# A change to a kernel

A Trainium2 kernel in Tile. Each change is traced through the code before it is run; then its result is given, and at the end why.

## The inputs

From the reference program:

~~~python
D_MODEL = 1024
BATCH = 1
SEQ = 512
DEPTH = 2
N_EVEN = (DEPTH + 1) // 2
N_ODD = DEPTH // 2
D_A = D_MODEL // 2
A_CONV = 3
D_B = D_MODEL // 2
POOL_WINDOWS = (2, 4, 8, 16)
POOL_GROUPS = len(POOL_WINDOWS)
POOL_GC = D_B // POOL_GROUPS
EV_IN = 3 * D_A + D_B
EV_MIX = D_A + D_B
D_C = D_MODEL // 2
HEAD_DIM = 64
H_C = D_C // HEAD_DIM
Q_BLOCK = 128
D_D = D_MODEL // 2
D_CONV = 31
OD_IN = 3 * D_C + H_C + 2 * D_D
OD_MIX = D_C + D_D
D_FF = int(math.ceil((8 * D_MODEL / 3) / 256) * 256)
ALPHA = (2.0 * DEPTH) ** 0.25
BETA = (8.0 * DEPTH) ** -0.25
LN_EPS = 1e-5
kernel_name = "hybrid_shortconv_pool_fox_conformer_deepnorm"
_drawn_inputs = setup_inputs
def setup_inputs(seed: int = 0) -> dict:
    key = jax.random.key(seed)
    ks = jax.random.split(key, 24)
    f32 = jnp.float32
    nrm = lambda k, shape, s: jax.random.normal(k, shape, f32) * s
    x = jax.random.normal(ks[0], (BATCH, SEQ, D_MODEL), f32)
    ev_w_in = nrm(ks[1], (N_EVEN, D_MODEL, EV_IN), D_MODEL ** -0.5)
    ev_conv_w = nrm(ks[2], (N_EVEN, A_CONV, D_A), A_CONV ** -0.5)
    ev_pool_w = nrm(ks[3], (N_EVEN, POOL_GROUPS, POOL_GC, POOL_GC), POOL_GC ** -0.5)
    ev_pool_scale = 1.0 + nrm(ks[4], (N_EVEN, D_B), 0.1)
    ev_w_out = nrm(ks[5], (N_EVEN, EV_MIX, D_MODEL), EV_MIX ** -0.5 * BETA)
    col_scale = jnp.ones((OD_IN,), f32).at[2 * D_C:3 * D_C].set(BETA)
    od_w_in = nrm(ks[6], (N_ODD, D_MODEL, OD_IN), D_MODEL ** -0.5) * col_scale
    od_forget_b = jax.random.uniform(ks[7], (N_ODD, H_C), f32, 1.0, 4.0)
    od_dw_w = nrm(ks[8], (N_ODD, D_CONV, D_D), D_CONV ** -0.5)
    od_dw_b = nrm(ks[9], (N_ODD, D_D), 0.02)
    od_cn_g = 1.0 + nrm(ks[10], (N_ODD, D_D), 0.05)
    od_cn_b = nrm(ks[11], (N_ODD, D_D), 0.02)
    od_w_out = nrm(ks[12], (N_ODD, OD_MIX, D_MODEL), OD_MIX ** -0.5 * BETA)
    ln_mix_g = 1.0 + nrm(ks[13], (DEPTH, D_MODEL), 0.05)
    ln_mix_b = nrm(ks[14], (DEPTH, D_MODEL), 0.02)
    ln_ffn_g = 1.0 + nrm(ks[15], (DEPTH, D_MODEL), 0.05)
    ln_ffn_b = nrm(ks[16], (DEPTH, D_MODEL), 0.02)
    ffn_w_in = nrm(ks[17], (DEPTH, D_MODEL, 2 * D_FF), D_MODEL ** -0.5)
    ffn_w_out = nrm(ks[18], (DEPTH, D_FF, D_MODEL), D_FF ** -0.5 * BETA)
    return {"x": x, "ev_w_in": ev_w_in, "ev_conv_w": ev_conv_w, "ev_pool_w": ev_pool_w,
            "ev_pool_scale": ev_pool_scale, "ev_w_out": ev_w_out, "od_w_in": od_w_in,
            "od_forget_b": od_forget_b, "od_dw_w": od_dw_w, "od_dw_b": od_dw_b,
            "od_cn_g": od_cn_g, "od_cn_b": od_cn_b, "od_w_out": od_w_out,
            "ln_mix_g": ln_mix_g, "ln_mix_b": ln_mix_b, "ln_ffn_g": ln_ffn_g,
            "ln_ffn_b": ln_ffn_b, "ffn_w_in": ffn_w_in, "ffn_w_out": ffn_w_out}
def setup_inputs(seed=0):
    import zlib
    import numpy as np
    out = dict(_drawn_inputs(seed))
    spreads = {}
    factors = {'od_forget_b': 176.4, 'od_dw_b': 8.0, 'od_cn_g': 5.919, 'od_cn_b': 22.564}
    for name, (base, spread) in spreads.items():
        noise = np.random.default_rng([zlib.crc32(name.encode()), seed]).standard_normal(out[name].shape)
        drawn = base * np.exp(spread * noise) if base else spread * noise
        out[name] = __import__('jax').numpy.asarray(drawn.astype(out[name].dtype))
    for name, factor in factors.items():
        out[name] = (out[name] * factor).astype(out[name].dtype)
    return out
~~~

## The kernel

This version passes the check below. Parts that the changes do not touch are left out, as marked.

~~~python
import itertools
import math
from contextlib import ExitStack
import concourse.bass as bass
import concourse.tile as tile
from concourse import mybir
from concourse.masks import make_identity
from concourse._compat import with_exitstack
F32 = mybir.dt.float32
F32R = mybir.dt.float32r
BF16 = mybir.dt.bfloat16
AF = mybir.ActivationFunctionType
ALU = mybir.AluOpType
PSUM = bass.MemoryType.PSUM
P = 128
S = 512
NT = S // P
D = 1024
KD = D // P
DFF = 2816
NF = DFF // P
DH = 512
HD = 64
NH = 8
KCONV = 31
ALPHA = 4.0 ** 0.25
EPS = 1e-5
NEG = -1e30
WPAD = 104
CP = 900
WARM = 6
START = "x0 x1 w0G x2 x3 w1G"
SPLIT = [(0, 256), (256, 512)]
FIRST = 2
PLAIN = 4
PART = 12
SHIFT = 16
DFIRST = 2
DG = 1
XA = 2
XG = (3, 8)
FPOS = 3
GT = (0, 31, 0, 4)
PRE = "C Q0 A0 Q1 V00 V01 A1 V10 V11"
SEQ = "S0 F0 T0 S1 S2 F1 F2 W T1 F3"
CS = [(4, 0), (4, 6), (5, 0), (5, 6)]
CW = [(6, 1), (6, 3), (6, 7), (6, 9)]
ZV = "VVAA"
LAST = "-- 00 01 10 11 20 21 --"
PIECES = [(896, 1024), (0, 512), (512, 896)]
@with_exitstack
def trunk(ctx, tc, x, ev_w_in, ev_conv_w, ev_pool_w, ev_pool_scale, ev_w_out, od_w_in,
          od_forget_b, od_dw_w, od_dw_b, od_cn_g, od_cn_b, od_w_out,
          ln_mix_g, ln_mix_b, ln_ffn_g, ln_ffn_b, ffn_w_in, ffn_w_out, out):
    nc = tc.nc
    pool = lambda name, bufs=1, **kw: ctx.enter_context(tc.tile_pool(name=name, bufs=bufs, **kw))
    const = pool("const")
    res = pool("res")
    rawp = pool("raw", 3)
    wtp = pool("wt", 8)
    wk = pool("wk", 2)
    banks = pool("banks", 1, space=PSUM)
    BANKS = dict(fl=2, sc=2, py=1, cv=1, tp=2)
    turn = itertools.cycle(("fl", "fl", "sc", "sc", "py", "cv"))
    def psum(tag=None):
        tag = tag or next(turn)
        return banks.tile([P, 512], F32, tag=tag, name=tag, bufs=BANKS[tag])
    def tpsum():
        return psum("tp")
    f32 = lambda ap: ap.bitcast(F32)
    def split(hi, lo, src, eng=None):
        nc.scalar.activation(hi, src, AF.Copy)
        (eng or nc.vector).tensor_tensor(lo, src, f32(hi), op=ALU.subtract)
    def mm3(acc, lh, ll, rh, rl, start, stop):
        nc.tensor.matmul(acc, lh, rh, start=start, stop=False)
        nc.tensor.matmul(acc, lh, rl, start=False, stop=False)
        nc.tensor.matmul(acc, ll, rh, start=False, stop=stop)
    def load_split(src, shape, eng=None, where=None):
        where = where or [dict(pool_=wtp, tag="wt", bufs=8)] * 2
        raw = rawp.tile([P] + shape, F32, tag="raw", name="raw")
        nc.sync.dma_start(raw, src)
        hi, lo = (w["pool_"].tile(w.get("shape", [P] + shape), F32R, tag=w["tag"], name="w", bufs=w["bufs"])
                  for w in where)
        if "shape" in where[0]:
            hi, lo = (w[:, :1024].rearrange("p (a b) -> p a b", b=shape[1]) for w in (hi, lo))
        split(hi, lo, raw, eng)
        return hi, lo
    def load_cols(w, c0, **kw):
        return load_split(w[:, c0:c0 + P].rearrange("(k p) c -> p k c", p=P), [KD, P], **kw)
    def load_rows(w, kp, c0, **kw):
        return load_split(w[kp * 256:(kp + 1) * 256, c0:c0 + 512].rearrange("(k p) c -> p k c", p=P),
                          [2, 512], **kw)
    wk.tile([P, WPAD], F32, tag="pad", name="wpad", bufs=1)
    xs = [res.tile([P, D], F32, tag=f"x{t}", name=f"x{t}") for t in range(NT)]
    xh = res.tile([P, KD, S], F32R, tag="xh", name="xh")
    xl = res.tile([P, KD, S], F32R, tag="xl", name="xl")
    ident = const.tile([P, P], F32, tag="ident", name="ident")
    make_identity(nc, ident)
    warm = const.tile([P, 2], F32, tag="warm", name="warm")
    nc.vector.memset(warm, 0.0)
    nc.scalar.activation(warm[:, 1:2], warm[:, 0:1], AF.Copy)
    warmup = psum("cv")
    for _ in range(WARM):
        nc.tensor.matmul(warmup[:, :P], ident, ident, start=True, stop=True)
    def transpose_x(t, gbt=None, tags=("tp", "tp")):
        for half in range(2):
            tp = psum(tags[half])
            for j in range(4):
                k = half * 4 + j
                nc.tensor.transpose(tp[:, j * P:(j + 1) * P], xs[t][:, k * P:(k + 1) * P], ident)
            src = tp
            if gbt is not None:
                src = wk.tile([P, S], F32, tag="sg", name="xt")
                for j in range(4):
                    k = half * 4 + j
                    blk = slice(j * P, (j + 1) * P)
                    if j < XA:
                        nc.scalar.activation(src[:, blk], tp[:, blk], AF.Identity,
                                             scale=gbt[:, 0, k:k + 1], bias=gbt[:, 1, k:k + 1])
                    else:
                        nc.vector.tensor_scalar(src[:, blk], tp[:, blk], gbt[:, 0, k:k + 1], gbt[:, 1, k:k + 1],
                                                op0=ALU.mult, op1=ALU.add)
            dst = (slice(None), slice(half * 4, half * 4 + 4), slice(t * P, (t + 1) * P))
            split(xh[dst], xl[dst], src.rearrange("p (j q) -> p j q", q=P))
    def project(accs, ws, ranges):
        for a, b in ranges:
            for acc, (wh, wl) in zip(accs, ws):
                for k in range(KD):
                    mm3(acc[:, a:b], wh[:, k, :], wl[:, k, :], xh[:, k, a:b], xl[:, k, a:b],
                        k == 0, k == KD - 1)
    ALL = [(0, S)]
    EDGE = [(0, 3 * P), (3 * P, S)]
    neghalf = const.tile([P, 1], F32, tag="neghalf", name="neghalf")
    nc.gpsimd.memset(neghalf, -0.5)
    def rstd_of(mv):
        rs = wk.tile([P, 2], F32, tag="rs", name="rs", bufs=4)
        nc.vector.tensor_scalar(rs[:, 0:1], mv[:, 1:2], EPS, None, op0=ALU.add)
        nc.gpsimd.tensor_tensor(rs[:, 1:2], rs[:, 0:1], neghalf, op=ALU.pow)
        return rs[:, 1:2]
    def residual(t, cols, acc, st, alpha=ALPHA):
        xc = xs[t][:, cols]
        if alpha == 1.0:
            nc.vector.tensor_tensor(xc, xc, acc, op=ALU.add)
        else:
            nc.vector.scalar_tensor_tensor(xc, xc, alpha, acc, op0=ALU.mult, op1=ALU.add)
        if st is not None:
            nc.vector.bn_stats(st, xc)
    lnt = const.tile([P, 3, 2, KD], F32, tag="lnt", name="lnt")
    def ln_params():
        rows = wk.tile([6 * KD, S], F32, tag="sg", name="rows")[:, :P]
        for i, (g, b) in enumerate(((ln_mix_g[0], ln_mix_b[0]), (ln_ffn_g[0], ln_ffn_b[0]),
                                    (ln_mix_g[1], ln_mix_b[1]))):
            for n, v in enumerate((g, b)):
                nc.sync.dma_start(rows[(2 * i + n) * KD:(2 * i + n + 1) * KD, :], v.rearrange("(k p) -> k p", p=P))
        tp = tpsum()
        nc.tensor.transpose(tp[:, :6 * KD], rows, ident[:6 * KD, :6 * KD])
        nc.vector.tensor_copy(lnt, tp[:, :6 * KD].rearrange("p (i n k) -> p i n k", i=3, n=2))
    def affine_steps(g, b, eng):
        gb = [wtp.tile([P, D], F32, tag="wt", name="gb") for _ in range(2)]
        for dst, v in zip(gb, (g, b)):
            nc.sync.dma_start(dst, v.partition_broadcast(P))
        return [lambda t=t, cs=slice(c * 512, (c + 1) * 512), v=v, op=op:
                eng.tensor_tensor(xs[t][:, cs], xs[t][:, cs], v[:, cs], op=op)
                for t in range(NT) for c in range(2) for v, op in zip(gb, (ALU.mult, ALU.add))]
    def late_affine(g, b, eng):
        steps = affine_steps(g, b, eng)
        with tc.high_priority(offset=-CP):
            for step in steps:
                step()
    def norm(t, st, gb, ln):
        mv = wk.tile([P, 2], F32, tag="mv", name="mv", bufs=4)
        nc.vector.bn_aggr(mv, st)
        rs = rstd_of(mv)
        if ln < 3:
            for c in range(2):
                xc = xs[t][:, c * 512:(c + 1) * 512]
                nc.vector.tensor_scalar(xc, xc, mv[:, 0:1], rs, op0=ALU.subtract, op1=ALU.mult)
            transpose_x(t, lnt[:, ln])
            return
        rows = slice(t * P, (t + 1) * P)
        for a, b in PIECES:
            xc, g, b_ = xs[t][:, a:b], gb[0][:, a:b], gb[1][:, a:b]
            if b == D:
                nb = wk.tile([P, 1], F32, tag="nb", name="nb")
                nc.vector.tensor_scalar(nb, mv[:, 0:1], rs, -1.0, op0=ALU.mult, op1=ALU.mult)
                nc.scalar.activation(xc, xc, AF.Identity, scale=rs, bias=nb)
                nc.gpsimd.tensor_tensor(xc, xc, g, op=ALU.mult)
                nc.gpsimd.tensor_tensor(xc, xc, b_, op=ALU.add)
                nc.scalar.dma_start(out[0, rows, a:b], xc)
            else:
                nc.vector.scalar_tensor_tensor(xc, xc, mv[:, 0:1], g, op0=ALU.subtract, op1=ALU.mult)
                nc.vector.scalar_tensor_tensor(xc, xc, rs, b_, op0=ALU.mult, op1=ALU.add)
                nc.sync.dma_start(out[0, rows, a:b], xc)
    class OutProj:
        def __init__(self, w, order, lhs, resident, resident_pool=lambda kp: None, eng=None, alpha=ALPHA):
            self.w, self.order, self.lhs, self.resident = w, order, lhs, resident
            self.resident_pool, self.eng, self.alpha = resident_pool, eng, alpha
            self.sts = [wk.tile([P, 3, 6], F32, tag="st", name="st", bufs=5) for _ in range(NT)]
            self.accs = {}
            self.ws = {}
        def load(self, kp, c, where=None):
            return load_rows(self.w, kp, c, eng=self.eng, where=where)
        def step(self, t, i, ws, part=None):
            q = slice(t * P, (t + 1) * P)
            for acc, cols in self.accs[t] if part is None else [self.accs[t][part]]:
                for kk in range(2):
                    lh, ll = self.lhs(2 * self.order[i] + kk)
                    mm3(acc, lh[:, q], ll[:, q], ws[0][:, kk, cols], ws[1][:, kk, cols],
                        i == 0 and kk == 0, i == len(self.order) - 1 and kk == 1)
        def first(self, i, tokens=range(NT)):
            if i not in self.ws:
                self.ws[i] = self.load(self.order[i], 0)
            for t in tokens:
                if i == 0:
                    self.accs[t] = [(psum("fl" if t < 2 else "sc"), slice(0, 512))]
                self.step(t, i, self.ws[i])
            if NT - 1 in tokens:
                del self.ws[i]
        def second(self, gb, ln):
            KP, order = len(self.order), self.order
            for t in range(NT):
                residual(t, slice(0, 512), self.accs[t][0][0], None if ln is None else self.sts[t][:, 0, :],
                         self.alpha)
                self.accs[t] = None
            tags = [["py"], ["cv"], ["fl"], ["fl", "sc"] if ln == 3 else ["fl"]]
            self.accs = [[(psum(tag)[:, :512 // len(ts)], slice(c * 256, c * 256 + 512 // len(ts)))
                          for c, tag in enumerate(ts)] for ts in tags]
            streamed = KP - self.resident
            for i in range(streamed):
                ws = self.load(order[i], 512)
                for t in range(NT):
                    self.step(t, i, ws)
            if ln is None:
                for t in range(NT):
                    residual(t, slice(512, D), self.accs[t][0][0], None, self.alpha)
# ... lines 236 to 245 left out
    def out_proj(gb, ln, *args, **kw):
        o = OutProj(*args, **kw)
        for i in range(len(o.order)):
            o.first(i)
        o.second(gb, ln)
    class Strassen:
        def __init__(self, hp):
            self.hp, self.z = hp, itertools.cycle(("py", "cv"))
        def block(self, kh, th):
            ks, ts = slice(4 * kh, 4 * kh + 4), slice(256 * th, 256 * th + 256)
            return xh[:, ks, ts], xl[:, ks, ts]
        def moving(self):
            V = nc.vector
            B = {(i, j): self.block(i, j) for i in range(2) for j in range(2)}
            new = lambda: rawp.tile([P, 4, 256], F32, tag="raw", name="comb")
            def less(eng, out, a, b):
                t = wtp.tile([P, 4, 256], F32, tag="wt", name="combl")
                eng.tensor_tensor(out, f32(a[0]), f32(b[0]), op=ALU.subtract)
                eng.tensor_tensor(t, f32(a[1]), f32(b[1]), op=ALU.subtract)
                eng.tensor_tensor(out, out, t, op=ALU.add)
            def minus(out, a, b):
                V.scalar_tensor_tensor(out, a, -1.0, f32(b[0]), op0=ALU.mult, op1=ALU.subtract)
                V.tensor_tensor(out, out, f32(b[1]), op=ALU.subtract)
            tile2 = lambda: [self.hp.tile([P, 4, 256], F32R, tag="T", name="T", bufs=6) for _ in range(2)]
# ... lines 270 to 274 left out
            minus(t2, t1, B[1, 1])
            split(*T2, t2)
            split(*T3, t3)
            split(*B[0, 1], t1)
            t4, T4 = new(), tile2()
            minus(t4, t2, B[1, 0])
            split(*T4, t4)
            self.B = dict(P1=B[0, 0], P2=B[1, 0], P3=B[1, 1], P4=T4, P5=B[0, 1], P6=T2, P7=T3)
        def split(self, raw):
            pair = [self.hp.tile([P, 4 * 256], F32R, tag="sw", name="sw", bufs=6).rearrange(
                "p (k c) -> p k c", c=256) for _ in range(2)]
            split(*pair, raw)
            return pair
        def load(self, w, n, out):
            raw = {}
            for key, row, c0 in (("11", 0, n * P), ("21", 0, DFF + n * P), ("22", 512, DFF + n * P),
                                 ("12", 512, n * P)):
                raw[key] = wtp.tile([P, 4, 256], F32, tag="wt", name="q" + key)
                nc.sync.dma_start(raw[key], w[row:row + 512, c0:c0 + 256].rearrange("(k p) c -> p k c", p=P))
            return dict(raw=raw, A={}, out=out)
        def add(self, g, name, a, b):
            raw = g["raw"]
            raw[name] = rawp.tile([P, 4, 256], F32, tag="raw", name="sum")
            nc.vector.tensor_tensor(raw[name], raw[a], raw[b], op=ALU.add)
        LEFT = dict(P1="11", P2="12", P3="S4", P4="22", P5="S1", P6="S2", P7="S3")
        def hi(self, g, name):
            g["A"][name] = [self.hp.tile([P, 4 * 256], F32R, tag="sw", name="sw", bufs=6).rearrange(
                "p (k c) -> p k c", c=256) for _ in range(2)]
            nc.scalar.activation(g["A"][name][0], g["raw"][self.LEFT[name]], AF.Copy)
        def lo(self, g, name):
            hi, lo = g["A"][name]
            nc.vector.tensor_tensor(lo, g["raw"][self.LEFT[name]], f32(hi), op=ALU.subtract)
        def product(self, g, name, bank, start=False, stop=False):
            (ah, al), (bh, bl) = g["A"][name], self.B[name]
            for i in range(2):
                acc, cols = bank[:, i * 256:(i + 1) * 256], slice(i * P, (i + 1) * P)
                for k in range(4):
                    for m, (l, r) in enumerate(((ah, bh), (ah, bl), (al, bh))):
                        nc.tensor.matmul(acc, l[:, k, cols], r[:, k, :], start=start and i == k == m == 0,
                                         stop=stop and i == 1 and k == 3 and m == 2, skip_group_check=True)
        halves = staticmethod(lambda t, j: t.rearrange("p (i s) -> p i s", i=2)[:, :, 256 * j:256 * (j + 1)])
        whole = staticmethod(lambda t: t.rearrange("p (i s) -> p i s", i=2))
        def copy(self, g, name, tag):
            g[name] = wk.tile([P, 512], F32, tag=tag, name=name)
            nc.scalar.activation(g[name], g["x"], AF.Copy)
        def gate(self, g, j):
            if j == 0:
                g["h"] = self.hp.tile([P, 2 * S], F32, tag="g", name="g", bufs=2)
            acc, part = (g["y"], g["u2"]) if j else (g["z"], g["c1"])
            nc.vector.tensor_tensor(self.halves(g["h"], j), self.whole(acc), self.whole(part), op=ALU.add)
        def silu(self, g, j):
            nc.scalar.activation(self.halves(g["h"], j), self.halves(g["h"], j), AF.Silu)
        def times(self, g, j):
            h = self.halves(g["h"], j)
            nc.vector.scalar_tensor_tensor(h, self.whole(g["u3"] if j else g["x"]), -1.0, h, op0=ALU.mult, op1=ALU.mult)
        def final(self, g, which):
            h, (hh, hl) = self.whole(g["h"]), g["out"]
            if which == "hi":
                nc.scalar.activation(hh, h, AF.Copy)
            else:
                nc.vector.tensor_tensor(hl, h, f32(hh), op=ALU.subtract)
        def opening(self, g):
            self.hi(g, "P1")
            self.add(g, "S1", "21", "22")
            self.lo(g, "P1")
        def group(self, g, last, load_next, then):
            V = nc.vector
            def if_last(f):
                if last:
                    f()
# ... lines 345 to 351 left out
            if_last(lambda: self.product(last, "P4", last["x"], stop=True))
            self.add(g, "S2", "S1", "11")
            if_last(lambda: self.hi(last, "P3"))
            if_last(lambda: self.lo(last, "P3"))
# ... lines 356 to 370 left out
            self.silu(g, 0)
            self.add(g, "S4", "S2", "12")
            g["y"] = psum("sc")
            self.product(g, "P5", g["y"], start=True)
            self.copy(g, "u2", "sg")
            if_last(lambda: self.silu(last, 1))
            if following:
                self.opening(following)
            else:
                then(0)
            if_last(lambda: self.times(last, 1))
# ... lines 382 to 389 left out
        def closing(self, last):
            V = nc.vector
# ... lines 392 to 403 left out
    def ffn(l):
        w_in, w_out = ffn_w_in[l], ffn_w_out[l]
        with tc.tile_pool(name=f"ffn{l}", bufs=1) as hp:
            pairs = []
            def new_pair():
                pairs.append([hp.tile([P, 2, S], F32R, tag="h", name=nm, bufs=PART) for nm in ("hh", "hl")])
                return pairs[-1]
            lhs = lambda k: [y[:, k % 2, :] for y in pairs[k // 2]]
            for n in range(PLAIN):
# ... lines 413 to 416 left out
                elif n >= FIRST:
                    accs = [psum(), psum()]
                    project(accs, [load_cols(w_in, n * P), load_cols(w_in, DFF + n * P)], ALL)
                pg, pu = accs[2 * n:2 * n + 2] if n < FIRST else accs
                if n % 2 == 0:
                    new_pair()
                sg = wk.tile([P, S], F32, tag="sg", name="sg")
                nc.scalar.activation(sg, pg, AF.Silu)
                h = wk.tile([P, S], F32, tag="h", name="h")
                nc.vector.tensor_tensor(h, pu, sg, op=ALU.mult)
                split(pairs[-1][0][:, n % 2, :], pairs[-1][1][:, n % 2, :], h)
            st = Strassen(hp)
            st.moving()
            hp.tile([P, SHIFT], F32, tag="shift", name="shift")
            def groups(ns, then=lambda i: None):
                ns, last = list(ns), None
                load = lambda: st.load(w_in, ns.pop(0), new_pair()) if ns else None
                g = load()
                st.opening(g)
                while g:
                    g, last = st.group(g, last, load, then), g
                st.closing(last)
            FIXED = {mybir.EngineType.PE, mybir.EngineType.Activation, mybir.EngineType.DVE}
            with tc.manual_schedule(engines=FIXED):
                o = OutProj(w_out, list(range(PART // 2)), lhs, 0)
                def load_out(i):
                    if i < PART // 2:
                        o.ws[i] = o.load(i, 0)
# ... lines 445 to 455 left out
            if l:
                g_, b_ = (hp.tile([P, 4 * 256], F32, tag="sw", name="gb", bufs=6) for _ in range(2))
# ... lines 458 to 463 left out
    par = const.tile([P, 4, 38], F32, tag="par", name="par")
    def params():
        rows = wk.tile([38, DH], F32, tag="sg", name="rows")
        nc.scalar.dma_start(rows[0:3, :], ev_conv_w[0])
        nc.scalar.dma_start(rows[3:4, :], ev_pool_scale)
        nc.scalar.dma_start(rows[4:35, :], od_dw_w[0])
        nc.scalar.dma_start(rows[35:36, :], od_dw_b)
        nc.scalar.dma_start(rows[36:37, :], od_cn_g)
        nc.scalar.dma_start(rows[37:38, :], od_cn_b)
        tp = tpsum()
        for j in range(4):
            nc.tensor.transpose(tp[:, j * 38:(j + 1) * 38], rows[:, j * P:(j + 1) * P], ident[:38, :38])
        nc.vector.tensor_copy(par, tp[:, :152].rearrange("p (j r) -> p j r", r=38))
    def even_mixer():
        w_in = ev_w_in[0]
        inv = const.tile([P, 16], F32, tag="inv", name="inv")
# ... lines 480 to 482 left out
        with tc.tile_pool(name="even", bufs=1) as ep:
            ys = [[ep.tile([P, 2, S], F32R, tag="y", name="y", bufs=8) for _ in range(2)] for _ in range(4)]
            HALF = [(0, 2 * P), (2 * P, S)]
            pw = []
            def pool_params():
                pwr = rawp.tile([P, 4, P], F32, tag="raw", name="pwr")
                nc.sync.dma_start(pwr, ev_pool_w[0].rearrange("g c d -> c g d"))
                pwh = ep.tile([P, 4, P], F32R, tag="pwh", name="pwh")
                pwl = ep.tile([P, 4, P], F32R, tag="pwl", name="pwl")
                split(pwh, pwl, pwr)
                return pwh, pwl
            def pool_in(pu, g):
                win = 2 ** (g + 1)
                u = ep.tile([P, S + P], F32, tag="u", name="u", bufs=2)
# ... lines 497 to 500 left out
                for i in range(g + 1):
                    n = ep.tile([P, S + P], F32, tag="sum", name="sum", bufs=3)[:, :S + 8]
# ... lines 503 to 505 left out
                y = wk.tile([P, S], F32, tag="h", name="pool")
# ... lines 507 to 509 left out
                zh = ep.tile([P, S], F32R, tag="zh", name="zh", bufs=2)
                zl = ep.tile([P, S], F32R, tag="zl", name="zl", bufs=2)
                split(zh, zl, y)
                return zh, zl
            def pool_out(g, zh, zl):
                py = psum()
                mm3(py, pw[0][:, g, :], pw[1][:, g, :], zh, zl, True, True)
                yh = ys[2 + g // 2][0][:, g % 2, :]
                nc.scalar.activation(yh, py, AF.Copy, scale=par[:, g, 3:4])
                nc.vector.scalar_tensor_tensor(ys[2 + g // 2][1][:, g % 2, :], py, par[:, g, 3:4], f32(yh),
                                               op0=ALU.mult, op1=ALU.subtract)
            ws = []
            for item in START.split():
                i = int(item[1])
                if item[0] == "x":
                    nc.sync.dma_start(xs[i], x[0, i * P:(i + 1) * P, :])
                    transpose_x(i, tags=(("tp", "tp"), ("sc", "sc"), ("py", "cv"), ("tp", "tp"))[i])
                else:
                    ws.append(load_cols(w_in, 3 * DH + i * P, eng=nc.gpsimd if item[2] == "G" else None))
            pus = [psum("fl"), psum("fl")]
            project(pus, ws, HALF)
# ... lines 531 to 540 left out
            for j in range(4):
# ... lines 542 to 546 left out
                cs = wk.tile([P, S], F32, tag="sg", name="cs")
                nc.scalar.activation(cs, pc, AF.Copy)
                cv = ep.tile([P, S + P], F32, tag="cv", name="cv", bufs=2)[:, :S + 2]
                nc.gpsimd.memset(cv[:, 0:2], 0.0)
                nc.vector.tensor_tensor(cv[:, 2:], pv, cs, op=ALU.mult)
                y = wk.tile([P, S], F32, tag="h", name="y")
# ... lines 553 to 556 left out
                nc.vector.tensor_tensor(y, pb, y, op=ALU.mult)
                split(ys[j // 2][0][:, j % 2, :], ys[j // 2][1][:, j % 2, :], y)
            out_proj(None, 0, ev_w_out[0], [2, 3, 0, 1], lambda k: [y[:, k % 2, :] for y in ys[k // 2]], 4,
                     lambda kp: [dict(pool_=ep, tag="wres", bufs=8)] * 2)
    def odd_mixer():
        w_in = od_w_in[0]
        FC = 3 * DH
        DC = 3 * DH + NH
        V = nc.vector
        G = nc.gpsimd
        with tc.tile_pool(name="odd", bufs=1) as op:
            identb = op.tile([P, P], BF16, tag="identb", name="identb")
            nc.gpsimd.tensor_copy(identb, ident)
            mask = op.tile([P, P], BF16, tag="mask", name="mask")
# ... lines 571 to 573 left out
            yc = [op.tile([P, 2, 2, S], F32R, tag="yc", name="yc", bufs=2) for _ in range(2)]
            convs = op.tile([P, 4, S], F32, tag="acc", name="convs")
            def conv(hp, j):
# ... lines 577 to 581 left out
                if n < KCONV:
                    prod = op.tile([P, 2, DH], F32, tag="np", name="prod", bufs=2)
                for i in range(n, KCONV):
# ... lines 585 to 587 left out
                    elif n == 0:
                        nc.scalar.activation(acc, hp[:, 0:S], AF.Identity, scale=tap(0), bias=par[:, j, 35:36])
                    else:
                        nc.scalar.activation(acc, hp[:, i:i + S], AF.Copy, scale=tap(i))
                for i in range(1, n):
                    V.scalar_tensor_tensor(acc if i == KCONV - 1 else part, hp[:, i:i + S], tap(i), part,
                                           op0=ALU.mult, op1=ALU.add)
                if 0 < n < KCONV:
                    V.tensor_tensor(acc, acc, part, op=ALU.add)
            lfh = op.tile([P, NT, NH], F32R, tag="lfh", name="lfh")
            lfl = op.tile([P, NT, NH], F32R, tag="lfl", name="lfl")
            small32 = op.tile([P, 64], F32, tag="small", name="small32")
            def forget_gates():
                fraw = rawp.tile([P, KD, P], F32, tag="raw", name="fraw")[:, :, :NH]
                nc.sync.dma_start(fraw, w_in[:, FC:FC + NH].rearrange("(k p) c -> p k c", p=P))
                fw = op.tile([P, KD, 2 * NH], F32R, tag="fw", name="fw")
                split(fw[:, :, 0:NH], fw[:, :, NH:], fraw)
                fb = small32[:, 32:64].rearrange("p (t h) -> p t h", h=NH)
                nc.sync.dma_start(fb, bass.AP(tensor=od_forget_b.tensor, offset=od_forget_b.offset,
# ... lines 607 to 613 left out
                fT = wk.tile([2 * NH, S], F32, tag="sg", name="fT")
# ... lines 615 to 621 left out
                small = wk.tile([P, S], F32, tag="h", name="gates")
# ... lines 623 to 640 left out
                V.scalar_tensor_tensor(lf, w, -2.0, zmin, op0=ALU.mult, op1=ALU.add)
                split(lfh, lfl, lf)
            for j in range(4):
                if j == 0:
                    ws = [load_cols(w_in, DC + i * DH + n * P, eng=G if n >= DG else None)
                          for n in range(DFIRST) for i in range(2)]
                    accs = [psum(tag) for _, tag in zip(ws, ("sc", "sc", "py", "fl"))]
                    project(accs, ws, SPLIT)
                elif j >= DFIRST:
                    ws = [load_cols(w_in, DC + i * DH + j * P, eng=G) for i in range(2)]
                    accs = [psum("fl" if j % 2 else "sc") for _ in range(2)]
                    project(accs, ws, ALL)
                pv, pg = accs[2 * j:2 * j + 2] if j < DFIRST else accs
                sg = wk.tile([P, S], F32, tag="sg", name="sg")
                nc.scalar.activation(sg, pg, AF.Sigmoid)
                hp = op.tile([P, S + KCONV - 1], F32, tag="hp", name="hp", bufs=4)
# ... lines 657 to 662 left out
            vs = [op.tile([P, NH, 2, HD], F32R, tag="v", name="v", bufs=4) for _ in range(NT)]
            wv, pvs = {}, {}
            def value_proj(half, u, ks=range(KD)):
# ... lines 666 to 678 left out
                if ks[-1] == KD - 1:
                    for i in range(2):
                        src = pvs[half, u][:, i * 256:(i + 1) * 256].rearrange("p (h c) -> p h c", c=HD)
                        hs = slice(4 * half, 4 * half + 4)
                        split(vs[2 * u + i][:, hs, 0, :], vs[2 * u + i][:, hs, 1, :], src)
            aug = op.tile([P, S], F32R, tag="aug", name="aug")
            def cumulate():
                trif = wk.tile([P, S], F32, tag="h", name="trif")
# ... lines 687 to 689 left out
                tri = wk.tile([P, S], F32R, tag="sg", name="tri")
# ... lines 691 to 693 left out
                terms.append(terms.pop(1))
                for i, (l, t) in enumerate(terms):
                    nc.tensor.matmul(pcum[:NH, t * P:], l[:, t, :], tri[:, :S - t * P],
                                     start=i == 0, stop=i == len(terms) - 1)
                rows = [aug[32 * i:32 * i + NH, :] for i in range(4)]
                nc.scalar.activation(rows[0], pcum[:NH, :], AF.Copy)
                V.tensor_tensor(rows[1], pcum[:NH, :], f32(rows[0]), op=ALU.subtract)
                nc.scalar.activation(rows[2], pcum[:NH, :], AF.Copy, scale=-1.0)
                V.scalar_tensor_tensor(rows[3], pcum[:NH, :], -1.0, f32(rows[2]), op0=ALU.mult, op1=ALU.subtract)
            def load_qk(j):
                raws = []
                for c in (j * P, DH + j * P):
                    raw = rawp.tile([P, KD, P], F32, tag="raw", name="raw")
                    nc.sync.dma_start(raw, w_in[:, c:c + P].rearrange("(k p) c -> p k c", p=P))
                    raws.append(raw)
                out_ = []
                for i in range(2):
                    wh = wtp.tile([P, KD, 2, HD], F32R, tag="wt", name="wqh")
                    wl = wtp.tile([P, KD, 2, HD], F32R, tag="wt", name="wql")
                    for n, raw in enumerate(raws):
                        split(wh[:, :, n, :], wl[:, :, n, :], raw[:, :, i * HD:(i + 1) * HD], G)
                    out_.append((wh, wl))
                return out_
            wqk = {}
            pqk = {}
            def qk_proj(h, ks=range(KD)):
                if ks[0] == 0:
                    if h % 2 == 0:
                        wqk[h], wqk[h + 1] = load_qk(h // 2)
                    pqk[h] = psum("fl")
                wh, wl = wqk[h]
                for k in ks:
                    mm3(pqk[h], wh[:, k, :, :].rearrange("p a c -> p (a c)"),
                        wl[:, k, :, :].rearrange("p a c -> p (a c)"), xh[:, k, :], xl[:, k, :],
                        k == 0, k == KD - 1)
            lo, up = slice(0, HD), slice(HD, P)
            Ts = [op.tile([P, 4, S], F32R, tag=f"qk{i}", name=f"qk{i}") for i in range(3)]
            for T in Ts:
                nc.gpsimd.memset(f32(T[HD:HD + 4, 2:4, :]), 1.0)
            def operands(h):
                T = Ts[h % 3]
                pq = pqk[h]
                nc.scalar.activation(T[lo, 0, :], pq[lo, :], AF.Copy, scale=1.0 / 8.0)
                V.scalar_tensor_tensor(T[up, 0, :], pq[lo, :], 1.0 / 8.0, f32(T[lo, 0, :]),
                                       op0=ALU.mult, op1=ALU.subtract)
                nc.scalar.activation(T[lo, 1, :], pq[up, :], AF.Copy)
                V.tensor_tensor(T[lo, 3, :], pq[up, :], f32(T[lo, 1, :]), op=ALU.subtract)
                nc.sync.dma_start(f32(T[lo, 2, :]), f32(T[lo, 0, :]))
                nc.sync.dma_start(f32(T[up, 1, :]), f32(T[lo, 1, :]))
                return T
            def add_cum(h, T):
                for i in range(2):
                    nc.sync.dma_start(f32(T[HD + 2 * i:HD + 2 * i + 2, 2 + i, :]),
                                      f32(aug[64 * i + h:64 * i + h + 33:32, :]))
            OFF = [0, 512, 896, 1152]
            POFF = [0, 128, 384, 768]
            def softmax(h, T):
                pr = op.tile([P, 1280], F32, tag="pr", name="pr", bufs=2)
                def stage(bs):
                    bank, c, parts = psum("sc"), 0, []
                    for b in bs:
                        n = (b + 1) * P
                        q = slice(b * P, n)
                        sc = bank[:, c:c + n]
                        c += n
                        nc.tensor.matmul(sc, T[:, 0, q], T[:, 1, :n], start=True, stop=False)
                        nc.tensor.matmul(sc[:, q], identb, mask, start=False, stop=False)
                        nc.tensor.matmul(sc, T[:HD + 4, 2, q], T[:HD + 4, 3, :n], start=False, stop=True)
                        parts.append((b, n, sc))
                    for b, n, sc in parts:
                        nm = wk.tile([P, 2], F32, tag="nm", name="nm", bufs=4)
                        sm = wk.tile([P, 2], F32, tag="sm", name="sm", bufs=4)
                        V.tensor_reduce(nm[:, 0:1], sc, axis=mybir.AxisListType.X, op=ALU.max, negate=True)
                        pb = pr[:, POFF[b]:POFF[b] + n]
                        nc.scalar.activation(pb, sc, AF.Exp, bias=nm[:, 0:1], accum_out=sm[:, 0:1])
                        V.reciprocal(sm[:, 1:2], sm[:, 0:1])
                        nc.scalar.activation(pb, pb, AF.Copy, scale=sm[:, 1:2])
                return pr, [lambda bs=bs: stage(bs) for bs in ((3,), (2, 0), (1,))]
            def transpose_p(pr):
                th = op.tile([P, 1280], F32R, tag="th", name="th", bufs=1)
                tl = op.tile([P, 1280], F32R, tag="tl", name="tl", bufs=1)
                def stage(kbs):
                    for kb in kbs:
                        n = S - kb * P
                        tp = tpsum()
                        for b in range(kb, NT):
                            nc.tensor.transpose(tp[:, (b - kb) * P:(b - kb + 1) * P],
                                                pr[:, POFF[b] + kb * P:POFF[b] + (kb + 1) * P], ident)
                        split(th[:, OFF[kb]:OFF[kb] + n], tl[:, OFF[kb]:OFF[kb] + n], tp[:, :n])
                return th, tl, lambda: stage((0, 1)), lambda: stage((2, 3))
            y32 = {}
            def weigh(h, th, tl):
                j, i = h // 2, h % 2
                if i == 0:
                    y32[j] = wk.tile([P, S], F32, tag="h", name="yatt")
                py = psum("py")
                terms = [(p, kb) for kb in range(NT) for p in (th, tl)]
                terms.append(terms.pop(1))
                for m, (p, kb) in enumerate(terms):
                    nc.tensor.matmul(py[:, kb * P:], vs[kb][:, h, :, :].rearrange("p a c -> p (a c)"),
                                     p[:, OFF[kb]:OFF[kb] + S - kb * P],
                                     start=m == 0, stop=m == len(terms) - 1)
                tmp = wk.tile([HD, S], F32, tag="sg", name="tmp")
                nc.scalar.activation(tmp, py[up, :], AF.Copy)
                V.tensor_tensor(y32[j][i * HD:(i + 1) * HD, :], py[lo, :], tmp, op=ALU.add)
                if i == 1:
                    split(yc[j // 2][:, j % 2, 0, :], yc[j // 2][:, j % 2, 1, :], y32[j], G if j < 3 else V)
            yds = []
            ns = []
            def conv_stats(t):
                if t % 2 == 0:
                    ns.append(op.tile([P, 2, DH], F32, tag="np", name="npair", bufs=2))
                tp = psum("cv")
                for j in range(4):
                    nc.tensor.transpose(tp[:, j * P:(j + 1) * P], convs[:, j, t * P:(t + 1) * P], ident)
                st = wk.tile([P, 6], F32, tag="cst", name="cst")
                mv = wk.tile([P, 2], F32, tag="mv", name="mv", bufs=4)
                V.bn_stats(st, tp)
                V.bn_aggr(mv, st)
                rs = rstd_of(mv)
                V.tensor_scalar(ns[-1][:, t % 2, :], tp, mv[:, 0:1], rs, op0=ALU.subtract, op1=ALU.mult)
            halfgb = small32[:, :8].rearrange("p (j r) -> p j r", r=2)
            V.tensor_scalar(halfgb, par[:, :, 36:38], 0.5, None, op0=ALU.mult)
            def conv_swish(j):
                if j >= 2:
                    j_ = j - 2
                    yds.append((Ts[2][:, 2 * j_, :], Ts[2][:, 2 * j_ + 1, :]))
                else:
                    yds.append([op.tile([P, S + KCONV - 1], F32R, tag="hp", name="yd", bufs=4)[:, :S] for _ in range(2)])
                pt = psum("cv")
                for t in range(NT):
                    nc.tensor.transpose(pt[:, t * P:(t + 1) * P], ns[t // 2][:, t % 2, j * P:(j + 1) * P], ident)
                y = wk.tile([P, S], F32, tag="h", name="yconv")
                z = wk.tile([P, S], F32, tag="sg", name="zconv")
                nc.scalar.activation(y, pt, AF.Tanh, bias=halfgb[:, j, 1:2], scale=halfgb[:, j, 0:1])
                if ZV[j] == "V":
                    V.tensor_scalar(z, pt, halfgb[:, j, 0:1], halfgb[:, j, 1:2], op0=ALU.mult, op1=ALU.add)
                else:
                    nc.scalar.activation(z, pt, AF.Identity, bias=halfgb[:, j, 1:2], scale=halfgb[:, j, 0:1])
                V.scalar_tensor_tensor(y, y, 1.0, z, op0=ALU.add, op1=ALU.mult)
                split(*yds[j], y)
            def lhs(k):
                if k >= 4:
                    return yds[k - 4]
                return yc[k // 2][:, k % 2, 0, :], yc[k // 2][:, k % 2, 1, :]
            spare = iter([dict(pool_=op, tag="v", bufs=4, shape=[P, 1024])] * 4
                         + [dict(pool_=op, tag="pr", bufs=2, shape=[P, 1280])] * 2
                         + [dict(pool_=op, tag=tag, bufs=1, shape=[P, 1280]) for tag in ("th", "tl")])
            proj = OutProj(od_w_out[0], [0, 2, 3, 1], lhs, 4, lambda kp: [next(spare), next(spare)], eng=G)
            ctx2 = ctx.enter_context(ExitStack())
            T = {}
            A, B = (0, 1), (2, 3)
            def new_head(h):
                T[h] = operands(h)
                add_cum(h, T[h])
            for op_ in PRE.split():
                if op_[0] == "V":
                    value_proj(int(op_[1]), int(op_[2]))
                elif op_ == "C":
                    cumulate()
                elif op_[0] == "Q":
                    qk_proj(int(op_[1]))
                    T[int(op_[1])] = operands(int(op_[1]))
                else:
                    add_cum(int(op_[1]), T[int(op_[1])])
            def qk(h):
                def part(i):
                    qk_proj(h, range(2 * i, 2 * i + 2))
                    if i == 3:
                        new_head(h)
                return [lambda i=i: part(i) for i in range(4)]
            done = {i: [] for i in range(3)}
            def part_of(token):
                if token == "--":
                    return lambda: None
                i, t = int(token[0]), int(token[1])
                done[i].append(t)
                return lambda: proj.first(i, (t,))
            parts = [part_of(token) for token in LAST.split()]
            fill = [qk(h) for h in range(2, NH)] + [parts[:4], parts[4:]]
            extra = {}
            for t in range(NT):
                extra.setdefault(CS[t], []).append(lambda t=t: conv_stats(t))
            for j in range(4):
                extra.setdefault(CW[j], []).append(lambda j=j: conv_swish(j))
            extra.setdefault(XG, []).append(lambda: late_affine(ln_ffn_g[0], ln_ffn_b[0], G))
            run = lambda key: [f() for f in extra.get(key, ())]
            ctx2.enter_context(tc.manual_schedule(engines={mybir.EngineType.PE}))
            pt, seq = {}, SEQ.split()
            for h in range(NH):
                probs, stages = softmax(h, T[h])
                for i, op_ in enumerate(seq):
                    g = h if i > seq.index("W") else h - 1
                    if op_[0] == "S":
                        stages[int(op_[1])]()
                    elif op_[0] == "F":
                        fill[h][int(op_[1])]()
                    elif g >= 0 and op_ == "W":
                        weigh(g, *pt[g][:2])
                    elif g >= 0 and op_[0] == "T":
                        if g not in pt:
                            pt[g] = transpose_p(last if g < h else probs)
                        pt[g][2 + int(op_[1])]()
                    run((h, i))
                last = probs
            run((NH, 0))
            tail = [op_ for op_ in ("T0", "T1") if seq.index(op_) < seq.index("W")]
            if NH - 1 not in pt:
                pt[NH - 1] = transpose_p(last)
            for t, op_ in zip(B, (tail + [None, None])[:2]):
                proj.first(0, (t,))
                if op_:
                    pt[NH - 1][2 + int(op_[1])]()
            weigh(NH - 1, *pt[NH - 1][:2])
            for i in range(1, 3):
                proj.first(i, [t for t in range(NT) if t not in done[i]])
            for g in (A, B):
                proj.first(3, g)
            ctx2.close()
            proj.second(None, 2)
    even_mixer()
    ffn(0)
    odd_mixer()
    ffn(1)
_INS = ["x", "ev_w_in", "ev_conv_w", "ev_pool_w", "ev_pool_scale", "ev_w_out", "od_w_in", "od_forget_b",
        "od_dw_w", "od_dw_b", "od_cn_g", "od_cn_b", "od_w_out", "ln_mix_g", "ln_mix_b", "ln_ffn_g",
        "ln_ffn_b", "ffn_w_in", "ffn_w_out"]
def kernel(**inputs):
    import numpy as np
    import concourse.bacc as bacc
    from concourse.bass_utils import run_bass_kernel_spmd
    nc = bacc.Bacc("TRN2", target_bir_lowering=False, num_devices=1)
    arrays, args = {}, []
    for name in _INS:
        a = np.ascontiguousarray(inputs[name])
        arrays[f"in_{name}"] = a
        args.append(nc.dram_tensor(f"in_{name}", a.shape, mybir.dt.from_np(a.dtype), kind="ExternalInput").ap())
    args.append(nc.dram_tensor("out_y", (1, S, D), F32, kind="ExternalOutput").ap())
    with tile.TileContext(nc, schedule_with_timeline_sim=True) as tc:
        trunk(tc, *args)
    r = run_bass_kernel_spmd(nc, [arrays], core_ids=[0])
    return r.results[0]["out_y"]
~~~

## The check

Each version is built for the chip and then run in the instruction-level simulator with its race detector on. The run must end, and the outputs must be finite and agree with the reference within bounds. A version can fail by a data race, a semaphore race, a deadlock, NaN or inf, wrong values, a read of memory that it has not written, or a refusal by the build. The simulator fills memory that was never written with NaN and refuses most reads of bytes that still belong to an earlier tile. Tile gives a tile its slot at its first write; tiles of one tag take their slots in the order in which the code first writes them, while other ready work may be reordered; a deadlock over slots is found when the kernel is built. The race detector takes semaphore waits and drains, with what follows from them, as order. Queue order serves between TensorE's matmuls and transposes, except in the row-tile case below; on another engine it does not order a compute instruction's write after an earlier compute instruction's read, whatever the distance. It also counts as data races, when nothing orders them, two engines on one PSUM bank and 32-partition quadrant, reads included; two matmuls from different row tiles of one tiling mode into one bank and quadrant; and two Pool instructions in which different Q7 cores both read or both write the same 16 partitions, the cores being counted from each operand's start partition. A wait on an engine's compute instruction covers its earlier compute instructions. Most reads of SBUF or PSUM bytes last written under another tensor's name are refused, padding included.

## Change 1, to the kernel above

~~~diff
--- before.py
+++ after.py
@@ -42,6 +42,7 @@
 FPOS = 3
 GT = (0, 31, 0, 4)
 PRE = "C Q0 A0 Q1 V00 V01 A1 V10 V11"
+SEQ0 = "F0 F1 S0 T0 S1 S2 F2 W T1 F3"
 SEQ = "S0 F0 T0 S1 S2 F1 F2 W T1 F3"
 CS = [(4, 0), (4, 6), (5, 0), (5, 6)]
 CW = [(6, 1), (6, 3), (6, 7), (6, 9)]
@@ -882,7 +883,7 @@
             pt, seq = {}, SEQ.split()
             for h in range(NH):
                 probs, stages = softmax(h, T[h])
-                for i, op_ in enumerate(seq):
+                for i, op_ in enumerate(seq if h else SEQ0.split()):
                     g = h if i > seq.index("W") else h - 1
                     if op_[0] == "S":
                         stages[int(op_[1])]()
~~~

### Trace

1. The diff, hunk by hunk.
 - Hunk 1 adds the module string `SEQ0 = "F0 F1 S0 T0 S1 S2 F2 W T1 F3"`. It allocates nothing.
 - Hunk 2 makes the inner loop of head 0 walk `SEQ0.split()`, while heads 1 to 7 still walk `seq`. It moves two parts of `qk(2)` ahead of the first softmax stage. Buffers involved: tags `raw`, `wt`, `fl` (F) and `sc`, `pr`, `nm`, `sm` (S). No shape or index expression changes.

2. Is every token still issued exactly once? `SEQ` holds S0 F0 T0 S1 S2 F1 F2 W T1 F3, ten tokens. `SEQ0` holds F0 F1 S0 T0 S1 S2 F2 W T1 F3, the same ten. Parsing is sound: the conditional sits inside `enumerate(...)`, and h = 0 is false, so only head 0 takes the new list. No part is dropped or doubled.

3. Does the position rule still hold? `g = h if i > seq.index("W") else h - 1` uses the old list, where W is at 7. In `SEQ0`, W is also at 7, T1 at 8, F3 at 9. Head 0 by hand:
 - i = 0 and 1: `fill[0][0]`, `fill[0][1]`.
 - i = 2: `stages[0]`.
 - i = 3: T0 with g = -1, skipped.
 - i = 4, 5: stages 1 and 2.
 - i = 6: F2.
 - i = 7: W with g = -1, skipped.
 - i = 8: T1 with g = 0, so `transpose_p(last if g < h else probs)` picks `probs`; `last`, not yet bound, is not evaluated.
 - i = 9: F3, which calls `new_head(2)`.
 Head 1 finds `0 in pt` and runs T0 at i = 2 and `weigh(0, ...)` at i = 7, as before. The last head and `tail` use `seq` untouched.

4. Does `run((h, i))` shift any work? The keys are `CS` (heads 4, 5), `CW` (head 6) and `XG = (3, 8)`. None has h = 0, so the moved positions have no attached work.

5. Does F1 still follow F0, with its operands written? F0 runs `qk_proj(2, range(0, 2))`; since `ks[0] == 0` and 2 is even it calls `load_qk(1)` and takes `pqk[2] = psum("fl")`, with start at k = 0. F1 does k = 2, 3; F2 k = 4, 5; F3 k = 6, 7 with stop. The accumulation in the bank keeps its order. Moving S0 between F1 and F2 puts other matmuls between them, but these go to an `sc` bank. The Trainium skill says a first-matmul flag clears only its own bank's written-bits, so `pqk[2]` keeps its sum. That suspicion closes.

6. Could F0 wait for something that S0 now issues later, given the PE order is manual? `load_qk(1)` needs two `raw` and four `wt` slots. Earlier users in the code are the gate, value and `load_qk(0)` weights. Those for heads 0 and 1 are read by `Q0` and `Q1`, and value work is in `PRE`; all PE readers therefore precede F0. The inside of `value_proj` is left out, but it is called before the loop. Softmax uses neither `raw` nor `wt`.

7. And the `fl` slot? `pqk[2]` takes a slot after `pqk[0]`, `pqk[1]` and the four `fl` tiles of `value_proj`. The first two are emptied by `operands(0)` and `operands(1)`, issued in `PRE` on ScalarE and VectorE, writing `Ts[0]` and `Ts[1]`; the value tiles are emptied by the split into `vs`, also in `PRE`. Nothing in them reads scores, so they finish without S0. No cycle.

8. Does S0 depend in reverse on something F now delays? S0 needs `T[0]`, filled by `operands(0)` and `add_cum(0, ...)` from `PRE`, plus `identb` and `mask`. Its `sc` bank, `pr`, `nm` and `sm` tiles share no tag with F0 or F1. So the first-write order within every tag is the same as before; only different tags interleave differently. On ScalarE and GpSimd the splits of `load_qk(1)` may now come before the exps; they wait on DMAs alone, so those engines advance.

9. Any unordered access? The two F parts read `xh`, `xl` and the new weights, and write an `fl` bank. S0 reads `T[0]` and writes `sc`. These memories are disjoint, and Tile derives waits from the traced accesses. `Ts[2]` is still written only at F3, so no read meets earlier or later data. In arithmetic each product and sum is unchanged.

10. Weighing up: the riskiest new access is F0's matmul on `wqk[2]` at the head of the PE order, since a slot cycle there would stop the build. It closes at `wqk[h], wqk[h + 1] = load_qk(h // 2)`, whose `wt` slots were last used by PE work in `PRE`, and at `pqk[h] = psum("fl")`, whose slot is freed by the split of `value_proj` into `vs`. The residue is rescheduling on the automatic engines. The forecast is a pass.

Verdict before the run: it passes the check (chance of passing: 95 in 100).

### Result

The version passed the check. It also gave the right result on a Trainium2 chip.

## Why change 1 passed

A near version read memory that it had not written, or went out of bounds:

~~~text
RuntimeError: Attempt to read data for sbuf tensor th_5707 (id: 645) accessed memory that's potentially conflicting with
  - g_4036 (line 323, id: 488)
~~~

From that version to this one:

~~~diff
--- before.py
+++ after.py
@@ -43,5 +43,5 @@
 GT = (0, 31, 0, 4)
 PRE = "C Q0 A0 Q1 V00 V01 A1 V10 V11"
-SEQ0 = "F0 F1 S0 S1 S2 F2 F3"
+SEQ0 = "F0 F1 S0 T0 S1 S2 F2 W T1 F3"
 SEQ = "S0 F0 T0 S1 S2 F1 F2 W T1 F3"
 CS = [(4, 0), (4, 6), (5, 0), (5, 6)]
~~~

The easiest place to break was the tail of head 0, where `T1` fills the upper half of the transposed probabilities; head 1's `T0` fills the rest. `weigh` reads all four blocks of `th` and `tl`, at `OFF = [0, 512, 896, 1152]`. `T0` runs `stage((0, 1))` and fills columns 0 to 895; `T1` runs `stage((2, 3))` and fills 896 to 1279.

In the passing version `T1` stands at index 8, past `seq.index("W")`, which is 7. So `g = h if i > seq.index("W") else h - 1` gives g = 0, and `pt[g] = transpose_p(last if g < h else probs)` makes head 0's tiles and fills the upper half. Head 1 then runs `T0` for g = 0 at index 2 and `W` at index 7.

The near string "F0 F1 S0 S1 S2 F2 F3" has no `T1`. Head 1's `T0` creates `pt[0]`, and its `W` reads columns 896 to 1279 that nothing wrote, because its own `T1` has g = 1. The message names `th` conflicting with `g`, an earlier tile left in those bytes. The simulator's refusal comes from the message; the missing write comes from the code. The moved `F0` and `F1` stand in both strings.

The trace in hindsight. Step 3 decided it: it ran `T1` at index 8 with g = 0, then head 1's `T0` and `weigh`. Step 2's token count also guards the near fault.

Step 9 is false in "`Ts[2]` is still written only at F3": `nc.gpsimd.memset(f32(T[HD:HD + 4, 2:4, :]), 1.0)` writes into all three tiles earlier, and `conv_swish` later writes `Ts[2]` through `yds`.

Step 8 is false in "they wait on DMAs alone": in `split` the GpSimd subtraction reads `f32(hi)`, which ScalarE writes first, and a `wt` tile must also wait until the earlier readers of its slot are done.

Step 10 named `F0`'s slots as the riskiest access; the near run, which has the same early `F0` and `F1`, failed over a tail token left out. Steps 6 and 10 rested on `value_proj`, whose tile uses are left out. The pass settles that no slot cycle arises from the earlier `F0` and `F1`, and the chip run gave the right result.

To carry over. When one iteration of a software-pipelined loop gets its own token list, check that every producer half whose consumer runs in the next iteration is still in that list, and that its index stays on the right side of the comparison that picks the head.
